# A change to a kernel

A Trainium2 kernel in raw Bass. Each change is traced through the code before it is run; then its result is given, and at the end why.

## The inputs

From the reference program:

~~~python
D_MODEL = 1024
BATCH = 1
SEQ = 512
DEPTH = 1
HEAD_DIM = 64
ROPE_THETA = 10000.0
EPS = 1e-6
ATTN_SCALE = HEAD_DIM ** -0.5
Q_BLOCK = 128
DSA_HEADS = 8
DSA_Q_RANK = 256
DSA_KV_RANK = 128
IDX_HEADS = 8
IDX_DIM = 64
IDX_SCALE = IDX_HEADS ** -0.5 * IDX_DIM ** -0.5
DSA_TOPK_MAX = 256
NSA_HEADS = 8
NSA_KV_HEADS = 2
NSA_GROUP = NSA_HEADS // NSA_KV_HEADS
CMP_BLOCK = 32
CMP_STRIDE = 16
SLC_BLOCK = 64
SLC_COUNT = 16
WINDOW = 512
FORCE_BONUS = 1e4
MIX_WIDTH = DSA_HEADS * HEAD_DIM + NSA_HEADS * HEAD_DIM
IN_SIZES = (DSA_Q_RANK, DSA_KV_RANK, IDX_DIM, IDX_HEADS,
            NSA_HEADS * HEAD_DIM, 3 * 2 * NSA_KV_HEADS * HEAD_DIM, NSA_HEADS * 3)
IN_WIDTH = sum(IN_SIZES)
MEM_LEN = 256
XATTN_HEADS = 4
XATTN_HEAD_DIM = 128
D_FF = 4 * D_MODEL
GRID_W = 64
CTX_LEN = 256
N_ADA = 6
HG_HEADS = 8
HG_DK = 128
HG_DV = 128
HG_CHUNK = 64
CONV_CH = 1024
CONV_K = 31
ATT_HEADS = 8
ATT_KV_HEADS = 4
ATT_GROUP = ATT_HEADS // ATT_KV_HEADS
HEAD_DIM_2 = 128
PEER_HEADS = 8
def setup_inputs(seed=0):
    out = dict(first_inputs(seed))
    for name, value in second_inputs(seed + 1).items():
        if name != "x":
            out[name + "_2"] = value
    return out
def setup_inputs(seed=0):
    import zlib
    import numpy as np
    out = dict(_drawn_inputs(seed))
    spreads = {}
    factors = {'dsa_ckv_g': 4.19,
     'dsa_qn_g': 6.202,
     'dsa_kn_g': 6.979,
     'nsa_qn_g': 6.222,
     'nsa_kn_g': 5.336,
     'norm2_g': 7.792,
     'mem_norm_g': 5.128,
     'xq_norm_g': 7.234,
     'xk_norm_g': 7.205,
     'norm3_g': 4.834,
     'conv_b_2': 60.778,
     'conv_ln_g_2': 19.187,
     'conv_ln_b_2': 19.49,
     'att_qn_g_2': 11.268}
    for name, (base, spread) in spreads.items():
        noise = np.random.default_rng([zlib.crc32(name.encode()), seed]).standard_normal(out[name].shape)
        drawn = base * np.exp(spread * noise) if base else spread * noise
        out[name] = __import__('jax').numpy.asarray(drawn.astype(out[name].dtype))
    for name, factor in factors.items():
        out[name] = (out[name] * factor).astype(out[name].dtype)
    return out
~~~

## The kernel

This version passes the check below. Parts that the changes do not touch are left out, as marked.

~~~python
from contextlib import ExitStack
import itertools
import numpy as np
import concourse.bass as bass
from concourse import mybir
F32 = mybir.dt.float32
U32 = mybir.dt.uint32
U8 = mybir.dt.uint8
ALU = mybir.AluOpType
ACT = mybir.ActivationFunctionType
AX = mybir.AxisListType.X
EPS = 1e-6
# ... lines 13 to 22 left out
NPAR = _o
# ... lines 24 to 29 left out
NCST = _o
# ... lines 31 to 33 left out
    def step(self, *name):
        self.n += 1
        if name:
            self.named[name] = self.n
        return self.sem, 1
    def at(self, *name):
        return self.sem, self.named.get(name, 1) if not self.known else self.named[name]
    def end(self):
        return self.sem, self.total
    def own(self, e):
        if self.n:
            e.wait_ge(self.sem, self.n)
        return e
# ... lines 47 to 54 left out
    P = property(lambda self: self.line("tensor"))
    A = property(lambda self: self.line("scalar"))
    V = property(lambda self: self.line("vector"))
    G = property(lambda self: self.line("gpsimd"))
class Count:
    def same(self, *args, **kw):
        return self
    wait_ge = then_inc = dma_start = indirect_dma_start = matmul = transpose = activation = same
# ... lines 63 to 66 left out
    for _ in range(n):
        if next(g, 0) == 0:
            return
def build(nc, d, out):
    ctx = ExitStack()
    with ctx:
# ... lines 73 to 75 left out
        A = ctx.enter_context(nc.sbuf_tensor("arena", [128, NF], F32))
        LM = ctx.enter_context(nc.sbuf_tensor("lmask", [128, 15 * 128], U8))
        PS = ctx.enter_context(nc.psum_tensor("ps", [128, 8, 512], F32))
        stages = []
        def stage(name):
            stages.append(Stage(name, sem))
# ... lines 82 to 84 left out
        def bank(t, which, line, *name):
            k = turn.get(which, 0)
            turn[which] = k + 1
            b = which[k % len(which)]
            if b in user:
                t.wait_ge(*user[b][0].at(*user[b][1]))
            user[b] = (line, name)
            where[line, name] = b
            return b
        def held(line, *name):
            return where.get((line, name), 0)
# ... lines 96 to 123 left out
        def take(n):
            o = top[0]
            top[0] += n
            assert top[0] <= NF, top[0]
# ... lines 128 to 132 left out
        CTf = take(2048)
        CT = CTf.rearrange("p (k n) -> p k n", k=8)
# ... lines 135 to 139 left out
        BASE = top[0]
# ... lines 141 to 146 left out
        ID = cs("id")
# ... lines 148 to 158 left out
        def turned(t, ps, src):
            return t.transpose(ps, src, ID[0:src.shape[0], 0:src.shape[0]])
# ... lines 161 to 166 left out
        def trans_scalar(a, st, tag, dst, nt, nk=8, flip=0, g=None):
            for k in range(nk):
                if (k + flip) % 2:
                    a.wait_ge(*st.P.at(tag, k))
                    kw = {} if g is None else {"scale": g[:, k:k + 1]}
                    a.activation(dst[:, k, 0:nt * 128], PS[:, held(st.A, tag, k), 0:nt * 128], ACT.Copy, **kw
# ... lines 173 to 212 left out
        def weights(s, first, last):
            for name, c in ORDER[first:last]:
# ... lines 215 to 218 left out
                src = {"w_xo": d["w_xo"], "w_in": d["w_in_b"] if c == 3 else None}.get(name)
                s.dma_start(panel(name, c), d[name.rstrip("+")][c] if src is None else src
# ... lines 221 to 258 left out
        def proj_scalar(a):
            for f in range(1, 16, 2):
# ... lines 261 to 263 left out
                a.activation(PJ[:, i, 512 * c:512 * c + n], PS[:, held(pj.A, "f", f), 0:n], ACT.Copy).then_inc(*pj.A.step("f", f))
# ... lines 265 to 271 left out
        VD = take(256).rearrange("p (i n) -> p i n", i=4)
# ... lines 273 to 292 left out
        def blocks_vector(v):
            v.wait_ge(*lp.A.at("kt", 0))
            lp.V.own(v)
            for n, src, o, pe in (("kb", KT, KBO, pr("pe", 0, 32)), ("vb", VT, VBO, pr("pe", 32, 32))):
                for q in range(4):
                    dst = PJ[:, q, o:o + 256].rearrange("p (l n) -> p l n", l=8)
                    s = src[:, 16 * (q // 2):16 * (q // 2) + 496].rearrange("p (n l) -> p l n", l=16)[:, 8 * (q % 2):8 * (q % 2) + 8, :]
# ... lines 300 to 361 left out
        def ada_tensor(t):
            t.wait_ge(*ad.V.at("sc", 1))
            for c in range(12):
                t.wait_ge(*loaded("w_ada", c))
                w = w3("w_ada", c)
                b = bank(t, BANKS, ad.A, "row", c)
                for k in range(8):
                    for j in range(4):
                        x = t.matmul(PS[32 * j:32 * j + 32, b, 0:128], SC[:, k, :], w[:, k, 128 * j:128 * j + 128], start=k == 0,
                                     stop=k == 7, tile_position=(0, 32 * j))
                x.then_inc(*ad.P.step("row", c))
                done("w_ada", c, ad.P)
                if c < 4:
                    yield
                    b = bank(t, BANKS, ad.A, "mod", c)
                    t.wait_ge(*ad.A.at("row", c))
                    turned(t, PS[:, b, 0:128], RB[:, 128 * (c % 2):128 * (c % 2) + 128]).then_inc(*ad.P.step("mod", c))
                yield
        def ada_scalar(a):
            for c in range(12):
                o = RB[:, 128 * (c % 2):128 * (c % 2) + 128]
                a.wait_ge(*ad.P.at("row", c))
# ... lines 384 to 387 left out
                a.activation(o, PS[:, held(ad.A, "row", c), 0:128], ACT.Copy).then_inc(*ad.A.step("row", c))
                if c < 4:
                    yield
                    a.wait_ge(*ad.P.at("mod", c))
                    a.activation(MOD[:, 4 * c:4 * c + 4, :], PS[:, held(ad.A, "mod", c), 0:128].rearrange("p (k r) -> p k r", r=32)[:, :, 0:2],
                                 ACT.Copy).then_inc(*ad.A.step("mod", c))
                else:
                    a.wait_ge(*ad.A.at("row", c))
# ... lines 396 to 404 left out
        RIS = [RI, CTf[:, 0:1920]]
# ... lines 406 to 431 left out
        def latent_scalar(a, ada):
            def gather(i):
# ... lines 434 to 437 left out
                a.activation(R[:, 0:512], PS[:, held(lt.A, "uq", i), :], ACT.Copy).then_inc(*lt.A.step("uq", i))
                a.wait_ge(*lt.P.at("iq", i))
                a.activation(R[:, 512:1024], PS[:, held(lt.A, "iq", i), :], ACT.Copy).then_inc(*lt.A.step("iq", i))
                a.wait_ge(*lt.P.at("kv", i))
                a.activation(R[:, 1536:1600], PS[:, held(lt.A, "kv", i), 0:64], ACT.Copy).then_inc(*lt.A.step())
                a.activation(VD[:, i, :], PS[:, held(lt.A, "kv", i), 64:128], ACT.Copy).then_inc(*lt.A.step("kv", i))
                for o, p, n in ((1024, 456, 512), (1600, 384, 64), (1664, 1224, 128), (1792, 1480, 128)):
                    a.activation(R[:, o:o + n], PJ[:, i, p:p + n], ACT.Copy).then_inc(*lt.A.step("ri", i))
# ... lines 446 to 449 left out
            a.activation(KCT[0:32, :], PS[0:32, held(cm.A, "k"), 0:128], ACT.Copy).then_inc(*cm.A.step("k"))
            for i in range(4):
                drain(ada, 4 if i < 3 else 10)
                for c in range(0, 18, 4):
                    w = min(4, 18 - c)
                    a.wait_ge(*lt.P.at("T", i, c))
                    a.activation(T[:, c:c + w, i * 128:(i + 1) * 128], tiles(PS[:, held(lt.A, "T", i, c), 0:w * 128]), ACT.Copy
# ... lines 457 to 459 left out
            for g in range(2):
                a.wait_ge(*cm.P.at("kc", g))
                a.activation(KC[:, g, :], PS[:, held(cm.A, "kc", g), 0:32], ACT.Copy).then_inc(*cm.A.step("kc", g))
# ... lines 463 to 509 left out
        def compress_tensor(t):
# ... lines 511 to 522 left out
            for l in range(32):
                for r in range(4):
                    x = t.matmul(PS[32 * r:32 * r + 32, b, 0:128], block_row(VBO, l), w[:, l * 128:(l + 1) * 128],
                                 start=l == 0, stop=l == 31, tile_position=(0, 32 * r))
# ... lines 527 to 592 left out
        KXT = CTf[:, 0:1024].rearrange("p (h n) -> p h n", h=4)
        VX = CTf[:, 1024:2048].rearrange("p (i n) -> p i n", i=2)
        ME = CTf.rearrange("p (i n) -> p i n", i=2)
# ... lines 596 to 632 left out
        def memory_scalar(a):
# ... lines 634 to 640 left out
            for k in range(8):
                a.wait_ge(*me.P.at("mt", k))
                a.activation(MT[:, k, :], PS[:, held(me.A, "mt", k), 0:256], ACT.Copy, scale=pr("nm")[:, k:k + 1]
                             ).then_inc(*me.A.step("mt", k))
                yield
            for n, buf in (("w_xk", KX), ("w_xv", VX)):
                for i in range(2):
                    a.wait_ge(*me.P.at(n, i))
                    a.activation(buf[:, i, :], PS[:, held(me.A, n, i), :], ACT.Copy).then_inc(*me.A.step(n, i))
# ... lines 650 to 652 left out
            for h in range(4):
                a.wait_ge(*me.P.at("kt", h))
                a.activation(KXT[:, h, :], PS[:, held(me.A, "kt", h), 0:256], ACT.Copy).then_inc(*me.A.step("kt", h))
# ... lines 656 to 720 left out
        def context_scalar(a):
            a.wait_ge(*lt.A.end())
            a.wait_ge(*cm.V.at("mod"))
            for k in range(8):
                a.wait_ge(*cx.P.at("mc", k))
                a.activation(CMT[k], PS[:, held(cx.A, "mc", k), 0:256], ACT.Identity, scale=MOD[:, 8 + k, 1:2], bias=MOD[:, k, 1:2]
# ... lines 727 to 729 left out
            for j, c in enumerate(CTXP):
# ... lines 731 to 733 left out
                for n in range(2 if by_token else 4):
# ... lines 735 to 738 left out
                    a.activation(CSTG[j % 2][:, m * n:m * n + m], PS[:, held(cx.A, "p", j, n), 0:m], ACT.Copy
# ... lines 740 to 751 left out
        def pair_scores(t, st, units, j, lag):
            for i in (j, j + 1):
                bank(t, (score_bank(i, units[i], lag),), st.V, "free", i)
            for i in (j, j + 1):
                u, b, r = units[i], score_bank(i, units[i], lag), 64 * (i - j)
                t.matmul(PS[:, b, 0:u["S"]], u["q"], u["k"][:, 0:u["S"]], start=True, stop=True, tile_position=(r, 0)
                         ).then_inc(*st.P.step("s", i))
        def soft_tensor(t, st, units, lag, hook=None, paired=False):
            n = len(units)
            for j in range(n + lag + 1):
# ... lines 762 to 784 left out
                if 0 <= jj < n:
# ... lines 786 to 791 left out
                    y.then_inc(*st.P.step("pv", jj))
# ... lines 793 to 797 left out
        def soft_scalar(a, st, units, lag, rows, npt, hook=None):
            n = len(units)
            for j in range(n + lag + 1):
                jj = j - lag
                if 0 <= jj < n:
                    nb = units[jj]["S"] // 128
                    if jj >= npt:
                        a.wait_ge(*st.P.at("pv", jj - npt))
                    for c in range(0, nb, 4):
                        w = min(4, nb - c)
                        a.wait_ge(*st.P.at("t", jj, c))
                        a.activation(u_turned[st, jj][:, c * 128:(c + w) * 128], PS[:, held(st.A, "pt", jj, c), 0:w * 128], ACT.Copy
                                     ).then_inc(*st.A.step("pt", jj, c))
                if j < n:
                    u, r, x = units[j], rows[j % 4], u_probs[st, j]
                    a.wait_ge(*st.V.at("max", j))
                    if u["mask"] is not None:
                        a.activation(x, x, ACT.Exp, bias=r[:, 1:2], scale=-1.0, accum_out=r[:, 2:3]).then_inc(*st.A.step("exp", j))
# ... lines 816 to 819 left out
                if 0 <= jj < n and units[jj]["by"] == "A":
                    u, r = units[jj], rows[jj % 4]
                    a.wait_ge(*st.V.at("part", jj))
                    a.wait_ge(*st.P.at("pv", jj))
# ... lines 824 to 826 left out
        def soft_vector(v, st, units, lag, rows, nsb, hook=None):
            n = len(units)
            for j in range(n + lag + 1):
                if j < n:
# ... lines 831 to 834 left out
                    if u["mask"] is not None:
                        st.V.own(v).tensor_tensor_reduce(x, scores(j, u, lag), u["mask"], -u["scale"], 3.0e38, ALU.add, ALU.min, r[:, 1:2]
# ... lines 837 to 841 left out
                if 0 <= jj < n:
# ... lines 843 to 848 left out
                    if u["by"] == "V":
                        v.wait_ge(*st.P.at("pv", jj))
# ... lines 851 to 860 left out
        SCALE = 64 ** -0.5
# ... lines 862 to 897 left out
        def before_scalar(a, qt):
# ... lines 899 to 911 left out
            a.activation(CSC, CSC, ACT.Exp, scale=SCALE).then_inc(*at1.A.step("ce", qt))
# ... lines 913 to 915 left out
            a.activation(PC, PS[:, held(at1.A, "pc", qt), 0:256].rearrange("p (g n) -> p g n", g=2), ACT.Copy
# ... lines 917 to 981 left out
        def after_scalar(a, qt):
            for k in (0, 4):
                a.wait_ge(*at1.P.at("o", qt, k))
                a.activation(OT[:, k:k + 4, qt * 128:qt * 128 + 128], tiles(PS[:, held(at1.A, "o", qt, k), :]), ACT.Copy
                             ).then_inc(*at1.A.step("o", qt, k))
        def o_dsa(qt, h):
            def f(a, ps, ri):
                if qt > 1:
                    a.wait_ge(*at1.P.at("o", qt - 2, 4))
                return a.activation(O1[qt % 2][:, 64 * h:64 * h + 64], ps, ACT.Copy, scale=ri)
# ... lines 992 to 996 left out
        for qt in range(4):
            S, qs = (qt + 1) * 128, slice(qt * 128, qt * 128 + 128)
            for h0 in range(0, 8, 2):
                two = [(h0, slice(0, 64)), (h0 + 1, slice(64, 128))]
                for h, hs in two:
                    units1.append(dict(q=T[hs, h // 2, qs], k=T[hs, 12, :], S=S, mask=MKS[qt % 2][:, 0:S] if qt else causal(0),
                                       scale=SCALE, v=[VD[:, a, :] for a in range(qt + 1)], out=o_dsa(qt, h), by="A", part=None))
                for br, kk, vv in ((1, 14, 1352), (2, 16, 1608)):
                    vo = vv + 64 * (h0 // 4)
                    for h, hs in two:
                        units1.append(dict(q=T[hs, 8 + h // 2, qs], k=T[hs, kk + h // 4, :], S=S, mask=causal(qt), scale=SCALE,
# ... lines 1008 to 1049 left out
        def pn_tensor(t, st, src, nk, ws, dst):
# ... lines 1051 to 1057 left out
            for i in range(4):
                for c, (name, cc, w) in enumerate(ws):
                    b = bank(t, BANKS, st.V, "x", i, c)
                    t.wait_ge(*loaded(name, cc))
                    mm_tok(t, b, src, nk, w, 512, i).then_inc(*st.P.step("x", i, c))
# ... lines 1063 to 1105 left out
        def o_x(qt, h):
            return lambda a, ps, ri: a.activation(OX[:, qt, 128 * h:128 * h + 128], ps, ACT.Copy, scale=ri)
# ... lines 1108 to 1132 left out
        def xattn_scalar(a):
            def turn_q(i):
                a.wait_ge(*xa.P.at("qt", i))
                a.activation(QXT[:, :, 128 * i:128 * i + 128], tiles(PS[:, held(xa.A, "qt", i), :]), ACT.Copy, scale=128 ** -0.5
                             ).then_inc(*xa.A.step("qt", i))
            for i in range(4):
                a.wait_ge(*xa.P.at("q", i))
                a.activation(QX[:, i, :], PS[:, held(xa.A, "q", i), :], ACT.Copy).then_inc(*xa.A.step("q", i))
# ... lines 1141 to 1168 left out
        def modulated_tensor(t, src, nt, tag, k):
            b = bank(t, (0, 1, 2, 3), ff.A if k % 2 else ff.V, tag, k)
            for i in range(nt):
                x = turned(t, PS[:, b, i * 128:(i + 1) * 128], src[:, i, k * 128:(k + 1) * 128])
            x.then_inc(*ff.P.step(tag, k))
        def modulated_scalar(a, nt, dst, r, tag, k):
            if k % 2:
                a.wait_ge(*ff.P.at(tag, k))
                a.activation(dst[:, k, :], PS[:, held(ff.A, tag, k), 0:128 * nt], ACT.Identity, scale=MOD[:, 8 + k, r:r + 1],
# ... lines 1178 to 1259 left out
        def aside_scalar(a):
            for j in range(NA):
                for i in range(4):
# ... lines 1263 to 1266 left out
                    a.activation(STG[:, 512 * (i % 2):512 * (i % 2) + 512], PS[:, held(asd.A, j, i), :], ACT.Copy
# ... lines 1268 to 1278 left out
        V = take(2048).rearrange("p (i n) -> p i n", i=4)
# ... lines 1280 to 1285 left out
        assert Z + 5184 <= NF - 1024, (Z + 5184, NF)
# ... lines 1287 to 1352 left out
        def log_scalar(a, st, r):
# ... lines 1354 to 1358 left out
            st.A.own(a).activation(lf, lf, ACT.Exp, scale=-1.0).then_inc(*st.A.step())
# ... lines 1360 to 1387 left out
        def hgrn_tensor(t, gq, fill):
# ... lines 1389 to 1433 left out
            for hp in range(2):
# ... lines 1435 to 1452 left out
                for h in range(2):
                    b = bank(t, (0, 1, 2, 3, 4, 5), st.V, "dg", hp, h)
# ... lines 1455 to 1457 left out
                    x.then_inc(*st.P.step("dg", hp, h))
                t.wait_ge(*st.V.at("dg", hp, 1))
# ... lines 1460 to 1480 left out
        def hgrn_scalar(a, gq, fill):
# ... lines 1482 to 1492 left out
            for dr, kk, zz, kkc, zzc in ((0, KF, BF, KFc, BFc), (1, KBk, BB, KBc, BBc)):
                a.wait_ge(s_gl, 48 * (gq + 1))
                a.activation(kkc, zzc, ACT.Sigmoid, scale=-1.0).then_inc(*st.A.step("zc", dr))
                for f in range(4):
                    ps = PS[:, held(st.A, "z", dr, f), :]
                    a.wait_ge(*st.P.at("z", dr, f))
                    a.activation(kk[:, 512 * f:512 * f + 512], ps, ACT.Sigmoid, scale=-1.0).then_inc(*st.A.step())
                    a.activation(zz[:, 512 * f:512 * f + 512], ps, ACT.Copy).then_inc(*st.A.step("z", dr, f))
# ... lines 1501 to 1503 left out
            for i in range(4):
                a.wait_ge(*st.P.at("v", i))
                a.activation(V[:, i, :], PS[:, held(st.A, "v", i), :], ACT.Copy).then_inc(*st.A.step("v", i))
# ... lines 1507 to 1513 left out
            for part in range(2):
                n = (256, 512)[part]
                for dr in range(2):
                    for h in range(4):
                        fill(1 - h % 2)
                        a.wait_ge(*st.P.at("kt", part, dr, h))
                        a.activation(KDT[h % 2][:, 0:n], PS[:, held(st.A, "kt", part, dr, h), 0:n], ACT.Copy
                                     ).then_inc(*st.A.step("kt", part, dr, h))
            for hp in range(2):
# ... lines 1523 to 1528 left out
                a.wait_ge(*st.P.at("dg", hp, 1))
                for j, B in enumerate((BF, BB)):
                    a.activation(QFB[j], B[:, 1024 * hp:1024 * hp + 1024], ACT.Exp).then_inc(*st.A.step("qf", hp))
                for h in range(2):
                    hh = 2 * hp + h
                    a.wait_ge(*st.P.at("o", hp, h))
                    a.activation(O3[:, :, 128 * hh:128 * hh + 128], tiles(PS[:, held(st.A, "o", hp, h), :]), ACT.Copy
# ... lines 1536 to 1562 left out
        def hgrn_vector(v, gq):
# ... lines 1564 to 1619 left out
            for hp in range(2):
# ... lines 1621 to 1661 left out
                for h in range(2):
                    v.wait_ge(*st.P.at("dg", hp, h))
                    st.V.own(v).copy_predicated(P3[:, h, :, :], m, c3(PS[:, held(st.V, "dg", hp, h), :])).then_inc(*st.V.step("dg", hp, h))
# ... lines 1665 to 1678 left out
        MIXf = take(4096)
        MIX = MIXf.rearrange("p (i n) -> p i n", i=4)
# ... lines 1681 to 1707 left out
        def merge_tensor(t, st, br, src, hook=None):
            for c in range(2):
                t.wait_ge(*loaded(MERGE[br], c))
                for i in range(4):
                    b = bank(t, BANKS, st.V, "m", br, c, i)
                    mm_tok(t, b, src, 8, w3(MERGE[br], c), 512, i).then_inc(*st.P.step("m", br, c, i))
# ... lines 1714 to 1728 left out
        def conv_tensor(t):
            for tag, src in (("mu", CV), ("var", OX2)):
# ... lines 1731 to 1735 left out
                for k in range(8):
                    x = t.matmul(PS[:, b, :], cs("one"), src[:, k, :], start=k == 0, stop=k == 7)
# ... lines 1738 to 1844 left out
        def mix_scalar(a):
# ... lines 1846 to 1852 left out
            for i in range(4):
                for c in range(2):
                    a.wait_ge(*mx.P.at("qa", i, c))
                    a.activation(QA[:, i, 512 * c:512 * c + 512], PS[:, held(mx.A, "qa", i, c), :], ACT.Copy
# ... lines 1857 to 1863 left out
            for h in range(1, 8, 2):
                a.wait_ge(*mx.P.at("qt", h))
                a.activation(QT[:, :, h, :], tiles(PS[:, held(mx.A, "qt", h), :]), ACT.Copy, scale=128 ** -0.5).then_inc(*mx.A.step("qt", h))
        def mix_vector(v):
# ... lines 1868 to 1872 left out
            for _ in range(8):
                made.append(1)
# ... lines 1875 to 1884 left out
        def mix_gpsimd(g):
# ... lines 1886 to 1897 left out
            for _ in range(8):
                made.append(1)
# ... lines 1900 to 1908 left out
        def o_a(qt, h):
            return lambda a, ps, ri: a.activation(OA[:, qt, 128 * h:128 * h + 128], ps, ACT.Copy, scale=ri)
# ... lines 1911 to 1914 left out
        def piece(o, n=1024):
            return A[:, o:o + n]
        o_ht, o_cs, o_t = BASE - 112 - NPAR - NCST - 2048 - 4096, BASE - 112 - NPAR - NCST + 272, W1
        o_qt, o_ktt, o_qa, o_ka, o_va, o_x = W1 + 4336, W1 + 8432, W1 + 11504, W1 + 15600, W1 + 18672, NSLOT * 4096
        o_end = W1 + 21808
        ROW0, GAIN, BIAS, TT0 = [piece(o_t + 1024 * j) for j in range(4)]
        LROW = [ROW0, GAIN, BIAS, TT0] + [piece(o_ka + 1024 * j) for j in range(3)] + [piece(o_cs)]
        TT = [TT0] + [piece(o_ktt + 1024 * j) for j in range(3)]
        XR = [piece(o_ka), piece(o_qa + 2048), piece(o_qa + 3072), piece(o_qa + 2048)]
        PARTS = ((0,), (1,), (2, 3))
        PBANKS = ((6, 7), (0, 1, 2), (0, 1, 2))
        AOT = (piece(o_ht), piece(o_va), piece(o_va, 2048))
        MXT = (piece(o_ht + 1024), piece(o_va + 1024), piece(o_x, 2048))
        HTT = (piece(o_ht + 2048), piece(o_va + 2048), piece(o_va, 2048))
        GATES = [piece(o_ht + 3072)] + [piece(o_qt + 1024 * j) for j in range(3)]
        QP = ([piece(o, 512) for o in (o_ht, o_ht + 512, o_ht + 3072, o_ht + 3584)], [piece(o_qa + 512 * j, 512) for j in range(4)],
              [piece(o_qt + 512 * j, 512) for j in range(8)])
        KK, STo = piece(o_cs + 2048, 256), piece(o_cs + 2048 + 768, 16)
# ... lines 1933 to 1943 left out
        def pairs_tensor(t, p, tag, src):
            for g, four in enumerate(pairs(p)):
                b = bank(t, PBANKS[p], tl.A, tag, p, g)
                for n, (k, _, i) in enumerate(four):
                    x = turned(t, PS[:, b, 128 * n:128 * n + 128], src(i)[:, 128 * k:128 * k + 128])
# ... lines 1949 to 1952 left out
        def pairs_scalar(a, p, tag, dst):
            for g in range(len(pairs(p))):
                a.wait_ge(*tl.P.at(tag, p, g))
                a.activation(dst[:, 512 * g:512 * g + 512], PS[:, held(tl.A, tag, p, g), :], ACT.Copy).then_inc(*tl.A.step(tag, p, g))
# ... lines 1957 to 1976 left out
        def tail_tensor(t, p, asked):
            P = PARTS[p]
            m = 128 * len(P)
            def product(hT, w, n, *name):
                b = bank(t, PBANKS[p], tl.V, *name)
# ... lines 1982 to 2000 left out
                    yield from product(by_feature(MXT[p]), w3(w_name("w_o2", p), c), n, "o", p, c, i)
                    done(w_name("w_o2", p), c, tl.P)
                    yield
            yield from norm_gap(p)
            for i in P:
                t.wait_ge(*tl.V.at("tt", i))
                for g in range(2):
                    b = bank(t, PBANKS[p], tl.A, "ht", i, g)
                    for k in range(4):
                        x = turned(t, PS[:, b, 128 * k:128 * k + 128], TT[i][:, 512 * g + 128 * k:512 * g + 128 * k + 128])
                    x.then_inc(*tl.P.step("ht", i, g))
                    yield
            yield from gap(p)
            t.wait_ge(*tl.A.at("ht", P[-1], 1))
            for g, (c, fs, ends) in enumerate(groups(p)):
                t.wait_ge(*loaded(w_name("w_pq", p), c))
                w, h = w3(w_name("w_pq", p), c), by_feature(HTT[p])
                b = bank(t, PBANKS[p], tl.A, "q", p, g)
                for f in fs:
                    for k in range(8):
                        x = t.matmul(PS[:, b, m * (f - fs[0]):m * (f - fs[0]) + m], w[:, k, 128 * f:128 * f + 128], h[:, k, :],
                                     start=k == 0, stop=k == 7)
                        if p and k in ((7,), (3, 7))[p - 1] and (f, k) != (fs[-1], 7):
                            yield
                x.then_inc(*tl.P.step("q", p, g))
                if ends:
                    done(w_name("w_pq", p), c, tl.P)
                    asked.append((p, c))
                yield
        def tail_scalar(a, p, asked):
            P = PARTS[p]
            for i in P:
                a.wait_ge(s_gate[i], 32)
                a.activation(GATES[i], GATES[i], ACT.Sigmoid).then_inc(*tl.A.step("gate", i))
            yield from pairs_scalar(a, p, "oa", AOT[p])
            yield from steps(2 * len(P) * fine(p))
            yield from gap(p)
            yield from pairs_scalar(a, p, "mx", MXT[p])
            yield from steps(2 * len(P) * fine(p))
            yield from norm_gap(p)
            for n, i in enumerate(P):
                for g in range(2):
                    a.wait_ge(*tl.P.at("ht", i, g))
                    a.activation(by_feature(HTT[p])[:, 4 * g:4 * g + 4, 128 * n:128 * n + 128],
                                 tiles(PS[:, held(tl.A, "ht", i, g), :]), ACT.Copy).then_inc(*tl.A.step("ht", i, g))
                    yield
            yield from gap(p)
            for g, (c, _, ends) in enumerate(groups(p)):
                yield from steps(fine(p) - 1)
                a.wait_ge(*tl.P.at("q", p, g))
                a.activation(QP[p][g], PS[:, held(tl.A, "q", p, g), :], ACT.Copy).then_inc(*tl.A.step("q", p, g))
                if ends:
                    asked.append((p, c))
                yield
        def tail_other_end(p, asked):
            yield from steps(2 * len(PARTS[p]))
            yield from gap(p)
            for c, _, ends in groups(p):
                yield from steps(fine(p) - 1)
                if ends:
                    asked.append((p, c))
# ... lines 2062 to 2068 left out
        def tail_vector(v, p, asked):
# ... lines 2070 to 2109 left out
            yield from tail_other_end(p, asked)
        def rows_load(g):
# ... lines 2112 to 2117 left out
            for dst, src in zip(LROW, (d["rows"][:, 0:1024], d["rows"][:, 2048:3072], d["rows"][:, 1024:2048], d["rows"][:, 4096:5120],
                                       ada_row(0), ada_row(2), ada_row(1), d["rows"][:, 5120:6144])):
                g.dma_start(dst, src).then_inc(s_rows, 16)
# ... lines 2121 to 2127 left out
        def tail_gpsimd(g, p, asked):
# ... lines 2129 to 2135 left out
                load_gate(g, 1)
                g.wait_ge(*tl.V.at("row0"))
            if p == 1:
                g.wait_ge(*a2.P.at("pv", 31))
                g.wait_ge(*a2.A.at("out", 31))
            if p == 2:
                g.wait_ge(s_xh[1], 16)
            for i in P:
                load_x(i)
            yield from pairs_other(p)
            yield from steps(2 * len(P) * fine(p))
            yield from gap(p)
            yield from pairs_other(p)
            for i in P:
                yield from steps(2 * fine(p) - 1)
                g.wait_ge(*tl.V.at("var", i))
                to_power(g, STo[:, 2:3]).then_inc(*tl.G.step("rstd", i))
                g.wait_ge(*tl.V.at("xn", i))
                g.dma_start(XH[i], XR[i]).then_inc(s_xh[min(i, 2)], 16)
                yield
            yield from norm_gap(p)
            yield from tail_other_end(p, asked)
        BL = 16
        FETCH = []
# ... lines 2160 to 2166 stand in the diff
        ROWS = len(FETCH)
        PLACES = [piece(o_cs + 1024), piece(o_ka + 1024), piece(o_ka + 2048), piece(o_cs), MIXf[:, 0:1024], piece(o_ht + 1024), piece(o_ka),
                  piece(o_ht + 2048)]
        FEW = len(PLACES)
        PLACES += [panel("w_pq++", c)[:, 1024 * j:1024 * j + 1024] for c in (1, 2, 3) for j in range(4)]
        MANY = len(PLACES)
        FROM = 440
        SPOT = [n % FEW if n < FROM else (n - FROM) % MANY for n in range(ROWS)]
        NTH, PREV, uses, user_row = [], [], [0] * MANY, [-1] * MANY
        for n_ in range(ROWS):
            uses[SPOT[n_]] += 1
            NTH.append(uses[SPOT[n_]])
            PREV.append(user_row[SPOT[n_]])
            user_row[SPOT[n_]] = n_
        NUMBER = {f: n for n, f in enumerate(FETCH)}
        s_row_in = [sem(f"s_in{j}") for j in range(MANY)]
        def fetched(f):
            return s_row_in[SPOT[NUMBER[f]]], 16 * NTH[NUMBER[f]]
        def row(f):
            return PLACES[SPOT[NUMBER[f]]]
# ... lines 2187 to 2193 stand in the diff
        o_sm = o_t + 4096
        V1 = piece(o_sm, 32).rearrange("p (f n) -> p f n", f=2)
        I1 = piece(o_sm + 32, 32).bitcast(U32).rearrange("p (f n) -> p f n", f=2)
        I1F = piece(o_sm + 64, 32).rearrange("p (f n) -> p f n", f=2)
        CI, CJ = [piece(o_sm + 96 + 16 * j, 16).bitcast(U32) for j in range(2)]
        HIf, CVv, T3 = [piece(o_sm + 128 + 16 * j, 16) for j in range(3)]
        EX, SMX = piece(o_sm + 176, 32), piece(o_sm + 208, 8)
        STn = piece(o_sm + 216, 16)
        assert o_end + 768 <= NF
        s_out = sem("s_out")
        pe = stage("peer")
        PART = (0, 1, 2, 2)
        def qp(i, c, f):
            if i > 1:
                o = 256 * (f % 2) + 128 * (i - 2)
                return QP[2][2 * c + f // 2][:, o:o + 128]
            return QP[i][c][:, 128 * f:128 * f + 128]
        def select_tensor(t, asked, ready):
            t.wait_ge(s_kk, 16)
            for i in range(4):
                for h in range(8):
                    c = h // 2
                    if h % 2 == 0:
                        while (PART[i], c) not in asked:
                            yield
                        b = bank(t, (3,) if i else PBANKS[0], pe.A, "sc", i, c)
                        t.wait_ge(*tl.A.at("q", PART[i], 2 * c + 1 if i > 1 else c))
                        for f in range(4):
                            x = t.matmul(PS[:, b, 128 * f:128 * f + 128], qp(i, c, f), KK[:, 128 * (f % 2):128 * (f % 2) + 128],
# ... lines 2223 to 2232 stand in the diff
                    c = h // 2
                    if h % 2 == 0:
                        while (PART[i], c) not in asked:
                            yield
                        if i or c > 1:
                            a.wait_ge(*pe.V.at("used", i - (c < 2), (h - 3) % 8))
                        a.wait_ge(*pe.P.at("sc", i, c))
                        a.activation(SCR[c % 2], PS[:, held(pe.A, "sc", i, c), :], ACT.Copy).then_inc(*pe.A.step("sc", i, c))
                        yield
                    for _ in range(25):
                        yield
                    gs = GS[i][:, 16 * h:16 * h + 16]
# ... lines 2245 to 2250 stand in the diff
            for i in range(4):
                for h in range(8):
                    if h % 2 == 0:
                        while (PART[i], h // 2) not in asked:
                            yield
                        yield
                    for _ in range(26):
                        yield
                    ready.append((i, h))
                    yield
        def select_vector(v, asked, ready):
            def top16(vals, idx, src):
                pe.V.own(v).max(vals[:, 0:8], src).then_inc(*pe.V.step())
                yield
                pe.V.own(v).max_index(idx[:, 0:8], vals[:, 0:8], src).then_inc(*pe.V.step())
                yield
                pe.V.own(v).match_replace(src, vals[:, 0:8], src, -3.0e38).then_inc(*pe.V.step())
                yield
                pe.V.own(v).max(vals[:, 8:16], src).then_inc(*pe.V.step())
                yield
                pe.V.own(v).max_index(idx[:, 8:16], vals[:, 8:16], src).then_inc(*pe.V.step())
                yield
            io = rep(cs("io"), 16)
            for i in range(4):
                for h in range(8):
                    hs = slice(16 * h, 16 * h + 16)
                    c, sc = h // 2, SCR[(h // 2) % 2]
                    if h % 2 == 0:
                        while (PART[i], c) not in asked:
                            yield
                        yield
                    v.wait_ge(*pe.A.at("sc", i, c))
                    for f in (0, 1):
                        o = 256 * (h % 2) + 128 * f
                        yield from top16(V1[:, f, :], I1[:, f, :], sc[:, o:o + 128])
                    pe.V.named["used", i, h] = pe.V.n
                    pe.V.own(v).tensor_copy(I1F, I1).then_inc(*pe.V.step())
                    v.tensor_tensor(CD.rearrange("p (a b) -> p a b", a=16), bc(V1[:, 0, :], 16), rep(V1[:, 1, :], 16), ALU.add
                                    ).then_inc(*pe.V.step())
                    yield
                    yield from top16(CVv, CI, CD)
                    for half in (0, 1):
                        pe.V.own(v)
                        if half:
                            v.tensor_scalar(CJ, CI, 15, None, ALU.bitwise_and).then_inc(*pe.V.step())
                        else:
                            v.tensor_scalar(CJ, CI, 4, None, ALU.logical_shift_right).then_inc(*pe.V.step())
                        pe.V.own(v).tensor_copy(HIf, CJ).then_inc(*pe.V.step())
                        yield
                        pe.V.own(v).tensor_tensor(ONE, bc(HIf, 16), io, ALU.is_equal).then_inc(*pe.V.step())
                        yield
                        pe.V.own(v).tensor_tensor(ONE, ONE, rep(I1F[:, half, :], 16), ALU.mult).then_inc(*pe.V.step())
                        yield
                        pe.V.own(v).tensor_reduce(EX[:, 16 * half:16 * half + 16], ONE, AX, ALU.add).then_inc(*pe.V.step())
# ... lines 2305 to 2310 stand in the diff
                    yield
                    v.wait_ge(*pe.A.at("ge", i, h))
                    pe.V.own(v).reciprocal(SMX[:, 1:2], SMX[:, 0:1]).then_inc(*pe.V.step())
                    pe.V.own(v).tensor_scalar(gs, gs, SMX[:, 1:2], None, ALU.mult).then_inc(*pe.V.step("gs", i, h))
                    ready.append((i, h))
                    yield
        BESIDE = 40
        HOOK = 10
        def in_order(e, part, select, gather=lambda n: None, behind=1):
            asked, ready = [], []
            first, chosen = part(e, 0, asked), select(asked, ready)
            others = itertools.chain([None] * behind, part(e, 1, asked), part(e, 2, asked))
            turns = [0]
            def advance(r):
                turns[0] += 1
                drain(chosen, 2 if r < 128 or turns[0] % 4 == 0 else 1)
                if r >= BESIDE and turns[0] % 3 == 0:
                    drain(others, 1)
            yield from first
            n = 0
            for r in range(ROWS):
                while n < ROWS and PREV[n] < r:
                    tab, i, j = FETCH[n]
                    while tab == "pu" and (i, j // 16) not in ready:
                        advance(r)
                    gather(n)
                    n += 1
# ... lines 2338 to 2359 stand in the diff
                        a.wait_ge(*pe.V.at("poly", i, j // BL))
# ... lines 2361 to 2370 stand in the diff
        YY, XHR = MIXf[:, 1024:2048], MIXf[:, 2048:3072]
        s_late, s_xhr = sem("s_late"), sem("s_xhr")
        def rows_gpsimd(g):
            def gather(n):
                tab, i, j = FETCH[n]
                if PREV[n] >= 0:
                    tab0, i0, j0 = FETCH[PREV[n]]
                    if tab0 == "pu":
                        g.wait_ge(*pe.V.at("dot", 128 * i0 + j0))
                    else:
                        g.wait_ge(*pe.P.at("add", 128 * i0 + j0))
                elif SPOT[n] in (1, 2):
                    g.wait_ge(*tl.V.at("rows"))
                elif SPOT[n] == 3:
                    g.wait_ge(*tl.V.at("bias"))
                elif SPOT[n] == 4:
                    g.wait_ge(*tl.P.at("mx", 0, 1))
                elif SPOT[n] == 5:
                    g.wait_ge(*tl.P.at("o", 0, 1, 0))
                elif SPOT[n] == 6:
                    g.wait_ge(s_xh[0], 16)
                elif SPOT[n] == 7:
# ... lines 2393 to 2400 stand in the diff
            for f in in_order(g, tail_gpsimd, select, gather):
                r = NUMBER[f] if f else -1
                if f == ("pu", 0, 12):
                    load_gate(g, 2)
                if f == ("pu", 0, 30):
                    load_gate(g, 3)
                if r == FIN[0] - 36:
                    g.wait_ge(*tl.V.at("tt", 3))
                    g.wait_ge(*tl.P.at("ht", 3, 1))
                    for dst, n in zip((LATE[0], LATE[2], LATE[3], LATE[4], LATE[5]), (3, 4, 5, 6, 7)):
                        g.dma_start(dst, d["rows"][:, 1024 * n:1024 * n + 1024]).then_inc(s_late, 16)
                    g.dma_start(LATE[1], ROWD[6:8, :].rearrange("c n -> (c n)").unsqueeze(0).broadcast_to([128, 1024])).then_inc(s_late, 16)
                for i in range(4):
                    if r == (FIN[i] - 30 if i != 1 else FIN[0] + 6):
                        if i:
                            g.wait_ge(s_out, 16 * i)
                        g.wait_ge(s_xh[min(i, 2)], 16 if i < 2 else 32)
                        g.dma_start(XHR, XH[i]).then_inc(s_xhr, 16)
                    if r == FIN[i]:
                        g.wait_ge(*pe.V.at("var", i))
# ... lines 2421 to 2426 stand in the diff
                if f and tab == "pu":
                    v.wait_ge(*fetched(f))
                    v.tensor_tensor_reduce(row(f), row(f), TT[i], 1.0, 0.0, ALU.mult, ALU.add, DOT[i % 2][:, j:j + 1]
                                           ).then_inc(*pe.V.step("dot", 128 * i + j))
                    if j % BL == BL - 1:
                        c = slice(j - BL + 1, j + 1)
                        x, w, y = DOT[i % 2][:, c], GS[i][:, c], T3
                        pe.V.own(v).tensor_tensor(y, x, x, ALU.mult).then_inc(*pe.V.step())
                        pe.V.own(v).tensor_scalar(y, y, 0.044715, 1.0, ALU.mult, ALU.add).then_inc(*pe.V.step())
                        pe.V.own(v).tensor_tensor(y, y, x, ALU.mult).then_inc(*pe.V.step("poly", i, j // BL))
                        v.tensor_tensor(w, w, x, ALU.mult).then_inc(*pe.V.step())
                        v.wait_ge(*pe.A.at("gelu", i, j // BL))
                        pe.V.own(v).tensor_tensor(w, w, y, ALU.mult).then_inc(*pe.V.step("wg", i, j // BL))
                r = NUMBER[f] if f else -1
                if r == FIN[0] - 16:
                    v.wait_ge(s_late, 96)
                    v.tensor_tensor(LATE[0], LATE[0], LATE[1], ALU.add).then_inc(*pe.V.step())
                    v.tensor_scalar(LATE[2], LATE[2], ALPHA, None, ALU.mult).then_inc(*pe.V.step())
                    v.tensor_scalar(LATE[3], LATE[3], ALPHA, None, ALU.mult).then_inc(*pe.V.step())
                for i in range(4):
                    if r == (FIN[i] - 14 if i != 1 else FIN[0] + 20):
                        v.wait_ge(s_xhr, 16 * (i + 1))
                        pe.V.own(v).tensor_tensor(XHR, XHR, LATE[2], ALU.mult).then_inc(*pe.V.step())
                        pe.V.own(v).tensor_tensor(XHR, XHR, LATE[3], ALU.add).then_inc(*pe.V.step())
# ... lines 2451 to 2633 left out
def _layout(i):
    i = {k: np.asarray(v) for k, v in i.items()}
# ... lines 2636 to 2676 left out
    a["pu"] = i["peer_u_2"][0]
    a["pv"] = i["peer_v_2"][0]
    return {k: np.ascontiguousarray(v) for k, v in a.items()}
def kernel(**inputs):
# ... lines 2681 to 2684 left out
    d = {n: nc.dram_tensor("in_" + n, a.shape, mybir.dt.from_np(a.dtype), kind="ExternalInput").ap() for n, a in arrays.items()}
    out = nc.dram_tensor("out_y", (1, 512, 1024), F32, kind="ExternalOutput").ap()
    build(nc, d, out)
    r = run_bass_kernel_spmd(nc, [{"in_" + n: a for n, a in arrays.items()}], core_ids=[0])
    return r.results[0]["out_y"]
~~~

## The check

Each version is built for the chip and then run in the instruction-level simulator with its race detector on. The run must end, and the outputs must be finite and agree with the reference within bounds. A version can fail by a data race, a semaphore race, a deadlock, NaN or inf, wrong values, a read of memory that it has not written, or a refusal by the build. The simulator fills memory that was never written with NaN and refuses most reads of bytes that still belong to an earlier tile.

## Change 1, to the kernel above

~~~diff
--- before.py
+++ after.py
@@ -2160,7 +2160,7 @@
         done_v = 0
         for n_ in range(1, 513):
             FETCH.append(("pu", (n_ - 1) // 128, (n_ - 1) % 128))
-            goal = 512 if n_ == 512 else max(0, n_ - max(24 - n_ // 64, 40 - max(0, n_ - 40) // 4))
+            goal = 512 if n_ == 512 else max(0, n_ - max(24, 40 - max(0, n_ - 40) // 4))
             while done_v < goal:
                 FETCH.append(("pv", done_v // 128, done_v % 128))
                 done_v += 1
@@ -2187,7 +2187,12 @@
         SCR = [CTf[:, 512 * j:512 * j + 512] for j in (1, 2)]
         CD = CTf[:, 256:512]
         ONE = CTf[:, 0:256].rearrange("p (s a) -> p s a", a=16)
-        DG = [CTf[:, 1536 + 128 * j:1664 + 128 * j] for j in range(4)]
+        NDG = 8
+        DG = [CTf[:, 1536 + 32 * j:1568 + 32 * j] for j in range(NDG)]
+        FOUR = CTf[:, 1792:1824]
+        EXF = CTf[:, 1824:1840]
+        GSV = [CTf[:, 1840 + 16 * j:1856 + 16 * j] for j in range(4)]
+        EXV = [o_.bitcast(U32) for o_ in (CTf[:, 1904:2032], piece(o_ht, 128), MIXf[:, 3072:3200], MIXf[:, 3200:3328])]
         GS = [piece(o_cs + 2304 + 128 * j, 128) for j in range(4)]
         EXU = [piece(o_end + 128 * j, 128).bitcast(U32) for j in range(4)]
         DOT = [piece(o_end + 512 + 128 * j, 128) for j in range(2)]
@@ -2223,10 +2228,20 @@
                                          start=True, stop=True)
                         x.then_inc(*pe.P.step("sc", i, c))
                         yield
-                    for _ in range(26):
+                    for _ in range(25):
                         yield
+                    t.wait_ge(*pe.V.at("exf", i, h))
+                    b = bank(t, (3,) if i else PBANKS[0], pe.A, "ev", i, h)
+                    regroup(t, b, EXF).then_inc(*pe.P.step("ex", i, h))
+                    yield
                     ready.append((i, h))
                     yield
+        def regroup(t, b, src):
+            for g in range(4):
+                for a in range(4):
+                    x = t.matmul(PS[32 * a:32 * a + 32, b, 0:16].rearrange("p (q g) -> p q g", g=4)[:, :, g], ID[:, 32 * g:32 * g + 32],
+                                 src.rearrange("p (q a) -> p q a", a=4)[:, :, a], start=True, stop=True, tile_position=(0, 32 * a))
+            return x
         def select_scalar(a, asked, ready):
             for i in range(4):
                 for h in range(8):
@@ -2245,6 +2260,9 @@
                     a.wait_ge(*pe.V.at("gd", i, h))
                     a.activation(gs, gs, ACT.Exp, accum_out=SMX[:, 0:1]).then_inc(*pe.A.step("ge", i, h))
                     yield
+                    a.wait_ge(*pe.P.at("ex", i, h))
+                    a.activation(EXV[i][:, 16 * h:16 * h + 16], PS[:, held(pe.A, "ev", i, h), 0:16], ACT.Copy
+                                 ).then_inc(*pe.A.step("ev", i, h))
                     ready.append((i, h))
                     yield
         def select_other(asked, ready):
@@ -2305,6 +2323,10 @@
                         yield
                     pe.V.own(v).scalar_tensor_tensor(out=EXU[i][:, hs], in0=EX[:, 0:16], scalar=128.0, in1=EX[:, 16:32], op0=ALU.mult,
                                                      op1=ALU.add).then_inc(*pe.V.step("sel", i, h))
+                    if i or h:
+                        v.wait_ge(*pe.P.at("ex", i - (h == 0), (h - 1) % 8))
+                    v.scalar_tensor_tensor(out=EXF, in0=EX[:, 0:16], scalar=128.0, in1=EX[:, 16:32], op0=ALU.mult, op1=ALU.add
+                                           ).then_inc(*pe.V.step("exf", i, h))
                     yield
                     gs = GS[i][:, hs]
                     pe.V.own(v).tensor_scalar(gs, CVv, CVv[:, 0:1], None, ALU.subtract).then_inc(*pe.V.step("gd", i, h))
@@ -2338,22 +2360,38 @@
                 yield FETCH[r]
                 advance(r)
             drain(others, ALLSTEPS)
+        REGROUP = {NUMBER["pu", i_, 16 * k_ + 15] + (4 if (i_, k_) < (3, 7) else 1): (i_, k_) for i_ in range(4) for k_ in range(8)}
+        REGROUPED = {r_ + (6 if (1, 0) <= f_ < (3, 7) else 0): f_ for r_, f_ in REGROUP.items()}
+        assert all(r_ < NUMBER["pv", i_, 16 * k_] for r_, (i_, k_) in REGROUPED.items())
         def rows_tensor(t):
             for f in in_order(t, tail_tensor, lambda *x: select_tensor(t, *x), behind=0):
+                if f and NUMBER[f] in REGROUP:
+                    i, k = REGROUP[NUMBER[f]]
+                    t.wait_ge(*pe.V.at("wg", i, k))
+                    b = bank(t, (3,) if i else PBANKS[0], pe.A, "wv", i, k)
+                    regroup(t, b, GS[i][:, 16 * k:16 * k + 16]).then_inc(*pe.P.step("wv", i, k))
                 if f and f[0] == "pv":
                     _, i, j = f
                     n, b = 128 * i + j, 4 + 2 * (i % 2)
+                    g = j % 4
                     if j == 0:
                         bank(t, (b,), pe.V, "y", i)
                         bank(t, (b + 1,), pe.V, "y", i)
                     t.wait_ge(*fetched(f))
                     t.wait_ge(*pe.A.at("dg", n))
                     for c in range(2):
-                        x = t.matmul(PS[:, b + c, :], DG[n % 4], row(f)[:, 512 * c:512 * c + 512], start=j == 0, stop=j == 127)
+                        x = t.matmul(PS[32 * g:32 * g + 32, b + c, :], DG[n % NDG], row(f)[:, 512 * c:512 * c + 512], start=j < 4,
+                                     stop=j > 123, tile_position=(0, 32 * g))
                     x.then_inc(*pe.P.step("add", n))
                 yield
         def rows_scalar(a):
             for f in in_order(a, tail_scalar, lambda *x: select_scalar(a, *x)):
+                if f and NUMBER[f] in REGROUPED:
+                    i, k = REGROUPED[NUMBER[f]]
+                    if 8 * i + k > 3:
+                        a.wait_ge(*pe.A.at("dg", 16 * (8 * i + k) - 49))
+                    a.wait_ge(*pe.P.at("wv", i, k))
+                    a.activation(GSV[k % 4], PS[:, held(pe.A, "wv", i, k), 0:16], ACT.Copy).then_inc(*pe.A.step("wv", i, k))
                 if f:
                     tab, i, j = f
                     if tab == "pu" and j % BL == BL - 1:
@@ -2361,10 +2399,13 @@
                         a.activation(T3, T3, ACT.Sigmoid, scale=2.0 * 0.7978845608028654).then_inc(*pe.A.step("gelu", i, j // BL))
                     if tab == "pv":
                         n = 128 * i + j
-                        a.wait_ge(*pe.V.at("wg", i, j // BL))
-                        if n > 3:
-                            a.wait_ge(*pe.P.at("add", n - 4))
-                        a.activation(DG[n % 4], ID, ACT.Copy, scale=GS[i][:, j:j + 1]).then_inc(*pe.A.step("dg", n))
+                        k = j // 16
+                        a.wait_ge(*pe.A.at("wv", i, k))
+                        if n == 0:
+                            a.wait_ge(*pe.V.at("four"))
+                        if n >= NDG:
+                            a.wait_ge(*pe.P.at("add", n - NDG))
+                        a.activation(DG[n % NDG], FOUR, ACT.Copy, scale=GSV[k % 4][:, j % 16:j % 16 + 1]).then_inc(*pe.A.step("dg", n))
                 yield
         LATE = [piece(o_x + 1024 * j) for j in range(4)] + [ROW0, GAIN]
         FIN = [max((520, 560, 0, 0)[i], NUMBER["pv", i, 127]) for i in range(4)]
@@ -2393,8 +2434,12 @@
                     g.wait_ge(*tl.P.at("q", 0, 3))
                 elif SPOT[n] >= FEW:
                     g.wait_ge(*tl.P.at("q", 2, 2 * (1 + (SPOT[n] - FEW) // 4) + 1))
-                g.wait_ge(*pe.V.at("sel", i, j // 16))
-                g.indirect_dma_start(PLACES[SPOT[n]], None, d[tab], bass.IndirectOffsetOnAxis(ap=EXU[i][:, j:j + 1], axis=0)
+                if tab == "pu":
+                    g.wait_ge(*pe.V.at("sel", i, j // 16))
+                else:
+                    g.wait_ge(*pe.A.at("ev", i, j // 16))
+                g.indirect_dma_start(PLACES[SPOT[n]], None, d[tab],
+                                     bass.IndirectOffsetOnAxis(ap=(EXU, EXV)[tab == "pv"][i][:, j:j + 1], axis=0)
                                      ).then_inc(s_row_in[SPOT[n]], 16)
             def select(asked, ready):
                 return select_other(asked, ready)
@@ -2421,6 +2466,9 @@
                         to_power(g, STn[:, 2:3]).then_inc(*pe.G.step("rstd", i))
                 yield
         def rows_vector(v):
+            v.tensor_tensor(FOUR, ID[:, 0:32], ID[:, 32:64], ALU.add).then_inc(*pe.V.step())
+            for g in (2, 3):
+                pe.V.own(v).tensor_tensor(FOUR, FOUR, ID[:, 32 * g:32 * g + 32], ALU.add).then_inc(*pe.V.step("four"))
             for f in in_order(v, tail_vector, lambda *x: select_vector(v, *x)):
                 if f:
                     tab, i, j = f
~~~

### Trace

1. The diff, hunk by hunk.
- FETCH: the lag's floor is a constant 24 instead of `24 - n_ // 64`.
- CTf 1536:2048 is recut: eight 32-wide DG, FOUR at 1792, EXF at 1824, GSV at 1840, EXV[0] at 1904:2032. EXV[1..3] go to o_ht and MIXf 3072:3328.
- select_tensor: `regroup` of EXF into bank 3 (banks 6, 7 for i = 0), step "ex".
- select_scalar: PSUM to EXV, step "ev".
- select_vector: EXF is written, step "exf".
- rows_tensor: a "wv" regroup of GS, in the same banks; the pv matmul is now 32 columns wide per quadrant.
- rows_scalar: GSV copied at REGROUPED rows; DG built from FOUR.
- gather: pv rows are indexed by EXV.
- rows_vector: FOUR is built first.

2. Arithmetic. `regroup` puts src[32g+m, 4q+a] at partition 32a+m, column 4q+g. Fetching column j = 4q+g thus gives partition 32a+m the row of token 32g+m, expert 4q+a. FOUR[p, m'] is 1 where p mod 32 = m', so the matmul into `PS[32 * g:32 * g + 32, ...]` sums four experts for the right tokens. 128 columns cover all 16 x 8 experts. The values are right.

3. PSUM bits. `start=j < 4` gives each quadrant g its own first matmul; the Trainium skill's PSUM page says the clear covers the bank on the quadrants written only. In `regroup` every matmul overwrites and nothing accumulates, so clearing bits costs no data. This closes.

4. Space. DG ends at 1536 + 256 = 1792, FOUR 1824, EXF 1840, GSV 1904, EXV[0] 2032 of 2048. EXV[1] lies on QP[0][0], whose own last reader is sc(0,0); ev(1,0) waits for ex(1,0), later on P; other users of these bytes are not traced. EXV[2] and EXV[3] lie on MIX tile 3, read by the part 2 "mx" transposes, which come before q of part 2 and so before sc(2,0). FOUR is written at the very start of rows_vector; the last earlier reader of CTf is in lines left out, so that stays open.

5. Same-engine order. FOUR uses `own` between its three adds. EXF's rewrite waits for ex of the previous head. GSV slot K waits for dg(16K-49), the last of chunk K-4. At pu number 16K+16 at least 16K-24 pv rows are already issued, so that self-wait is behind it. The wait for `four` precedes the first DG.

6. Step counts of the select generators. For an even head all take 28 steps, for an odd head 27. Counting an even head from 0: tensor sc at 0, vector exf at 25, tensor ex at 26, scalar Exp at 26, scalar ev at 27, ready at 27. The order by itself holds: ev (27) precedes the next use of the bank in the next head.

7. Assert on REGROUPED. In the steady state a pu and a pv alternate, so pv 16K comes about 19 rows after pu 16K+15 (zero-based); the copy at +10 is earlier. For (3,7) it is +1 against pv 496 at +10. The assert holds.

8. Can the three users of bank 3 meet in different orders on tensor and scalar? For i >= 1, "sc", "ev" and "wv" all call `bank(t, (3,) ...)`, which waits for the previous user's pe.A step. Tensor issues wv(i,k) at row r0+4. Scalar releases it only at `r_ + (6 if (1, 0) <= f_ < (3, 7) else 0)`, row r0+10. Between the two bodies both engines run `advance` six times, at rows r0+4 to r0+9, each draining `chosen`.

9. Suppose sc(i',c) falls in these advances. Tensor calls `bank(t, (3,) ...)`; `user[3]` is (pe.A, wv), so tensor waits for scalar's wv copy. Scalar, in the same advances, meets `a.wait_ge(*pe.P.at("sc", i, c))` before it reaches row r0+10. Scalar waits for tensor's sc, tensor for scalar's wv. The same holds for ex, with `a.wait_ge(*pe.P.at("ex", i, h))`, when steps 26 and 27 both fall inside. Both queues are in order, so nothing passes the blocked waits.

10. Is such a meeting avoided by the row arithmetic? Select takes 4 x 220 = 880 steps. Row 0 needs 14 advances, and (0,1) five more, so turns are r + 19; after row 127 there are about 294 steps at most. From then on a row gives 1 step, 2 on every fourth turn: 1.25 per row. Select therefore cannot end before about row 128 + 586/1.25 = 597, and stalls on `asked` only make it later.
pu(1,15) is FETCH index 143 + 119 = 262, so the first bank 3 window is rows 266 to 271, then every 32 rows, to about row 970 for (3,6).

11. Phase. 32 rows are 40 select steps, and a pair of heads is 55 steps. Windows therefore start at phases 40 apart modulo 55, which visits all eleven residues spaced 5 apart in eleven windows. Six consecutive turns contain at least one multiple of 4, so a window has at least 7 steps. A 7-step window with starts spaced 5 must cover step 0, the sc step, in one of them. Tiles 2 and 3 give an almost unbroken 440 steps, which is eleven windows, whatever the hidden gap lengths set as the start. The ex steps at 26 and 53 add further hits, so the first meeting is probably earlier.

12. For i = 0 the copy has no +6, so wv and its release stand at the same row with no advance between; this window is empty. That shows the fault lies only in the delayed copies for i >= 1.

13. Remaining places. A pv gather waits for ev(i, j//16); `ready` is appended after ev on scalar, and the pu of the same chunk was already gated by it, so that wait is met. The y banks 6 and 7 for tile 1 are taken after wv(0,7), by the assert. EXV as U32 is written by a converting Copy of integers below 16384, exact in fp32.

14. Weighing: the arithmetic holds. The circular wait of steps 8 to 11 is met on every schedule, because it lies in program order on two in-order queues. The open point on CTf before FOUR is only possible. The forecast is that tensor and scalar stop on each other at bank 3 during the rows of tiles 1 to 3.

Verdict before the run: it deadlocks (chance of passing: 7 in 100).

### Result

The version deadlocked.

~~~text
DeadlockException: Deadlock detected!
simulate(): machine quiescent with 6 timeline(s) still parked — deadlock:
  Core 0: PE waits for ACT, ACT waits for PE.
  Core 0: PE is stuck at I-8034 (EventSemaphore, just before kernel.py:2227): peer_scalar (Sem229) is 175 and must be >= 178. ACT I-13308 (Activation, kernel.py:2255) would add 1, but ACT is stuck at it; 480 more instructions would add to it.
  Core 0: ACT is stuck at I-13308 (Activation, kernel.py:2255): peer_tensor (Sem230) is 151 and must be >= 152. PE I-8038 (Matmult, kernel.py:2227) would add 1, but comes 4 instructions after I-8034, where PE is stuck; 440 more instructions would add to it.
  Core 0: PL is stuck at I-24189 (EventSemaphore, just before kernel.py:2441): peer_tensor (Sem230) is 151 and must be >= 153. PE I-8038 (Matmult, kernel.py:2227) would add 1, but comes 4 instructions after I-8034, where PE is stuck; 440 more instructions would add to it.
  Core 0: SP is stuck at I-28170 (DMACopy, kernel.py:220): tail_tensor (Sem227) is 41 and must be >= 43. PE I-8060 (Matmult, kernel.py:1983) would add 1, but comes 22 instructions after I-8034, where PE is stuck; 14 more instructions would add to it.
  Core 0: DVE is stuck at I-20247 (EventSemaphore, just before kernel.py:2281): peer_scalar (Sem229) is 175 and must be >= 176. ACT I-13308 (Activation, kernel.py:2255) would add 1, but ACT is stuck at it; 480 more instructions would add to it.
~~~

## Trying a fix

Steps 8 and 9 found the cycle: PE must see `peer_scalar` 178, the delayed `wv` copy, before `sc`, while ACT waits for `peer_tensor` 152, that `sc`. Two neighbouring slips need mending too: `ev` one call after `ex`, and `behind=0` letting `asked` release tensor's `select` three turns early.

~~~diff
--- before.py
+++ after.py
@@ -2026,6 +2026,7 @@
                 if ends:
                     done(w_name("w_pq", p), c, tl.P)
+                yield
+                if ends:
                     asked.append((p, c))
-                yield
         def tail_scalar(a, p, asked):
             P = PARTS[p]
@@ -2260,8 +2261,8 @@
                     a.wait_ge(*pe.V.at("gd", i, h))
                     a.activation(gs, gs, ACT.Exp, accum_out=SMX[:, 0:1]).then_inc(*pe.A.step("ge", i, h))
-                    yield
                     a.wait_ge(*pe.P.at("ex", i, h))
                     a.activation(EXV[i][:, 16 * h:16 * h + 16], PS[:, held(pe.A, "ev", i, h), 0:16], ACT.Copy
                                  ).then_inc(*pe.A.step("ev", i, h))
+                    yield
                     ready.append((i, h))
                     yield
@@ -2362,5 +2363,5 @@
             drain(others, ALLSTEPS)
         REGROUP = {NUMBER["pu", i_, 16 * k_ + 15] + (4 if (i_, k_) < (3, 7) else 1): (i_, k_) for i_ in range(4) for k_ in range(8)}
-        REGROUPED = {r_ + (6 if (1, 0) <= f_ < (3, 7) else 0): f_ for r_, f_ in REGROUP.items()}
+        REGROUPED = REGROUP
         assert all(r_ < NUMBER["pv", i_, 16 * k_] for r_, (i_, k_) in REGROUPED.items())
         def rows_tensor(t):
~~~

Every bank 3 write and its scalar release now fall in the same row or the same `select` call, in one order on both engines. The calls per head stay 28 and 27. `asked` on tensor now grows in the turn in which the others' does, provided the left-out tail generators yield equally often. The earlier `wv` copy still finds its GSV slot free. What remains is a later overlap in reused space that the deadlock hid. Chance of passing: 76 in 100.

The patched version passed the check.

The run confirms that the three edits together end the deadlock, with no race or wrong value behind it that the check reports (not run on a chip). It tested none of them alone. The patch cures the fault. It gives up the six rows of slack between tensor's `wv` and ACT's copy, and tensor's early start on `asked`. The equal yields of the left-out tail generators were a guess, and the pass alone does not prove them.

## Why change 1 failed

The code decides: PE and ACT must meet the users of PSUM bank 3 in one order, because `bank` makes PE wait for the previous user's ACT step. Before the change, `sc` was the only printed user of bank 3 in these rows. Its one generator gave both engines the same order, whatever their lag.

On a chip the same two instruction streams would wait for ever: the Trainium skill's page "Trainium Architecture — The Big Picture" gives each engine its own stream, synchronized only by semaphores (not run).

The trace in hindsight. Steps 8 and 9 decided it: wv issued, its ACT release delayed, sc between. The counts fit step 10's first window. PE's 151 steps are 21 sc and ex, 9 wv and 121 adds, so PE stands just after row 266, before sc(1,3).

Step 12's "the fault lies only in the delayed copies for i >= 1" holds for the cycle met here, but it is too narrow as a guide to the repair. By the code, even without the delay, a wv row between ex and the ev one step later inverts bank 3. So does a wv row between PE's sc and ACT's later one. The patched version changes both places, and neither was run alone.

Step 11's eleven windows rest on a guess about stalls and were not needed: the first window met sc(1,3). Its "must cover step 0" also puts PE and ACT at one select phase. ACT's select ran about three rows behind, so sc has to fall early in PE's window to fall before ACT's copy too, and the certainty claimed there does not follow. Step 4's doubt over CTf before FOUR rested on left-out lines. The patched version keeps that code and passed, so the simulator does not object; the chip stays unsettled.

To carry over. When a new user joins a PSUM bank rotation fed by interleaved generators, list the bank's users in program order on the producing and on the releasing engine, including generator lags and where each `yield` falls. An inversion in which each engine waits for the other is a deadlock.
